# A change to a kernel

A Trainium2 kernel in raw Bass. Each change is traced through the code before it is run; then its result is given, and at the end why.

## The inputs

From the reference program:

~~~python
D_MODEL = 1024
BATCH = 1
SEQ = 1024
DEPTH = 1
CHUNK = 64
Q_BLOCK = 128
SGU_CHUNK = 128
HEAD_DIM = 64
D_ATTN = D_MODEL // 2
N_ATTN_HEADS = D_ATTN // HEAD_DIM
D_SGU = D_MODEL // 2
SGU_GROUP_DIM = 64
N_SGU_GROUPS = D_SGU // SGU_GROUP_DIM
D_MIX = D_ATTN + D_SGU
D_IN = 3 * D_ATTN + N_ATTN_HEADS + 2 * D_SGU
D_FF = -(-8 * D_MODEL // (3 * 256)) * 256
EPS = 1e-6
CTX_LEN = 256
GRID_W = 64
N_HEADS = 16
N_KV_HEADS = 4
GROUP = N_HEADS // N_KV_HEADS
HEAD_DIM_2 = D_MODEL // N_HEADS
ATTN_WIDTH = N_HEADS * HEAD_DIM_2
KV_WIDTH = N_KV_HEADS * HEAD_DIM_2
WINDOW = 128
ROPE_BASE = 10000.0
CONV_WIDTH = D_MODEL
CONV_SIZE = 3
N_EXPERTS = 16
EXPERT_FF = D_MODEL
CAPACITY_FACTOR = 2
N_MOD = 6
IN_WIDTH = ATTN_WIDTH + 2 * KV_WIDTH + 3 * CONV_WIDTH + 2 * D_MODEL
NEG_INF = -1e30
_drawn_inputs = setup_inputs
def setup_inputs(seed=0):
    out = dict(first_inputs(seed))
    for name, value in second_inputs(seed + 1).items():
        if name != "x":
            out[name + "_2"] = value
    return out
def setup_inputs(seed=0):
    import zlib
    import numpy as np
    out = dict(_drawn_inputs(seed))
    spreads = {}
    factors = {'sgu_ln_g': 4.874,
     'sgu_ln_b': 8.0,
     'ctx_2': 20.699,
     'b_mod_2': 3.038,
     'norm1_g_2': 7.39,
     'attn_sink_2': 8.0,
     'norm2_g_2': 51.621,
     'final_norm_g_2': 7.518,
     'c_ctx_2': 5.181,
     'w_proj_attn_2': 3.121}
    for name, (base, spread) in spreads.items():
        noise = np.random.default_rng([zlib.crc32(name.encode()), seed]).standard_normal(out[name].shape)
        drawn = base * np.exp(spread * noise) if base else spread * noise
        out[name] = jnp.asarray(drawn.astype(out[name].dtype))
    for name, factor in factors.items():
        out[name] = (out[name] * factor).astype(out[name].dtype)
    return out
~~~

## The kernel

This version passes the check below. Parts that the changes do not touch are left out, as marked.

~~~python
from contextlib import ExitStack
import numpy as np
import concourse.bass as bass
from concourse import mybir
F32 = mybir.dt.float32
F32R = mybir.dt.float32r
U32 = mybir.dt.uint32
ALU = mybir.AluOpType
ACT = mybir.ActivationFunctionType
AX = mybir.AxisListType
KB = 256
EPS = 1e-6
NEG = -1.0e30
NT = 8
SLAB = 204.25
# ... lines 16 to 22 stand in the diff
    "pool_once": "xt2 gu_sum h_out hx2_last st_sum zmul tn_diff_p y_low_p",
    "rows_dma": "rows_in xrows_in", "grow_dma": "sqrow_a crows_in", "sqrow_dma": "sqrow_b", "x1_dma": "x1_back cx_in",
    "mod_st00": "mod_st00 x2s0", "mod_st01": "mod_st01 x2s1", "mod_st10": "mod_st10 x2s2", "mod_st11": "mod_st11 x2s3",
    "g_st0": "x1s4 x2s4 g_st0", "g_st1": "x1s5 x2s5 g_st1", "g_st2": "x1s6 x2s6 g_st2", "g_st3": "x1s7 x2s7 g_st3",
    "scaled_a": "at_scaled_a zu_scaled_a",
    "scaled_v": "x_scaled at_scaled_v zu_scaled_v xt1_scaled xt1_diff_v",
    "scaled_p": "at_scaled_p xt1_diff_p",
    "high": "x_high at_high zu_high xn2_high h_high md_high tn_high o2_high y_high m2_high xe_high hb_high",
    "low": "x_low at_low zu_low xn2_low h_low o2_low y_low m2_low hb_low xe_low md_low tn_low",
# ... lines 32 to 36 left out
    "pe_route": "a2_turned lg_acc lc_acc x3_turned aff_turned", "act_route": "lg_exp act_table x3T_out_a x3_scaled",
# ... lines 38 to 49 left out
class Marks:
    def __init__(self, new_sem):
        self.new_sem, self.sems, self.count, self.value = new_sem, {}, {}, {}
    def sem(self, name):
        name = SEM_OF.get(name, name)
# ... lines 55 to 57 left out
    def counted(self, name):
        return self.count.get(SEM_OF.get(name, name), 0)
# ... lines 60 to 62 left out
    def then_inc(self, sem, by):
        return self
class Engine:
# ... lines 66 to 68 left out
    def did(self, name, *key):
        return self._counted(name, key, 1)
# ... lines 71 to 74 left out
    def _counted(self, name, key, by):
        m = self.marks
        m.count[SEM_OF.get(name, name)] = m.counted(name) + by
        m.value[(name, *key)] = m.value[(name,)] = m.counted(name)
        return m.sem(name), by
    def wait_ge(self, name, *key):
        m = self.marks
        if self.e is None:
            return
        value = m.value[(name, *key)] if key or name[-1] != "~" else m.counted(name)
        sem = m.sem(name)
        if self.seen.get(sem.name, 0) < value:
            self.e.wait_ge(sem, value)
            self.seen[sem.name] = value
# ... lines 89 to 99 left out
    def matmul(self, o, l, r, first, last, **k):
        return Unsent() if self.e is None else self.e.matmul(o, l, r, start=first, stop=last, **k)
    def transpose(self, o, i, ident):
        return Unsent() if self.e is None else self.e.transpose(o, i, ident)
    def activation(self, o, i, fn, **k):
        return Unsent() if self.e is None else self.e.activation(o, i, fn, **k)
    def tensor_tensor(self, o, a, b, op):
        return Unsent() if self.e is None else self.e.tensor_tensor(o, a, b, op)
    def tensor_scalar(self, o, a, s1, s2, op0, *op1):
        return Unsent() if self.e is None else self.e.tensor_scalar(o, a, s1, s2, op0, *op1)
    def scalar_tensor_tensor(self, o, a, s, b, op0, op1):
        return Unsent() if self.e is None else self.e.scalar_tensor_tensor(out=o, in0=a, scalar=s, in1=b, op0=op0, op1=op1)
    def tensor_tensor_reduce(self, **k):
        return Unsent() if self.e is None else self.e.tensor_tensor_reduce(**k)
    def tensor_tensor_scan(self, *a):
        return Unsent() if self.e is None else self.e.tensor_tensor_scan(*a)
    def tensor_copy(self, o, i):
        return Unsent() if self.e is None else self.e.tensor_copy(o, i)
    def tensor_reduce(self, *a):
        return Unsent() if self.e is None else self.e.tensor_reduce(*a)
    def reciprocal(self, o, i):
        return Unsent() if self.e is None else self.e.reciprocal(o, i)
    def memset(self, o, v):
        return Unsent() if self.e is None else self.e.memset(o, v)
    def affine_select(self, **k):
        return Unsent() if self.e is None else self.e.affine_select(**k)
    def bn_stats(self, o, i):
        return Unsent() if self.e is None else self.e.bn_stats(o, i)
    def bn_aggr(self, o, i):
        return Unsent() if self.e is None else self.e.bn_aggr(o, i)
    def stream_shuffle(self, o, i, order):
        return Unsent() if self.e is None else self.e.stream_shuffle(o, i, order)
    def max(self, o, i):
        return Unsent() if self.e is None else self.e.max(o, i)
# ... lines 134 to 140 left out
        return Unsent() if self.e is None else self.e.dma_start(o, i, accum_op=ALU.add)
# ... lines 142 to 151 left out
def wrows(w, c0, n, k0=0, nk=8):
# ... lines 153 to 155 left out
def half512(h):
    return slice(h * 512, (h + 1) * 512)
# ... lines 158 to 163 left out
):
    ctx = ExitStack()
    with ctx:
# ... lines 167 to 182 left out
        def piece(kb, n, dt):
            at_ = (int(kb * KB), n, dt)
            if at_ not in pieces:
                assert at_[0] + n <= SLAB * KB, (kb, n)
                pieces[at_] = nc.alloc_sbuf_tensor_at(f"m{len(pieces)}", [128, n], dt, offset=base + 4 * at_[0])
            return pieces[at_][:]
# ... lines 189 to 192 left out
        PS = ctx.enter_context(nc.psum_tensor("PS", [128, 8, 512], F32))
# ... lines 194 to 200 left out
        def ar(kb, *dims):
            return shaped(piece(AR0 + kb, int(np.prod(dims)), F32), dims)
        def rr(kb, *dims):
            return shaped(piece(AR0 + kb, int(np.prod(dims)), F32R), dims)
        sil = [ar(152, 512), ar(154, 512)]
# ... lines 206 to 209 left out
        WT = []
# ... lines 211 to 214 left out
        def rows4(w, c0, k0, nk=4, gain=None):
            WT.append(([(whole, wrows(w, c0, 512, k0, nk))], nk, 512, None if gain is None else gain + k0))
        def pair(wa, ca, cb_, gain=None):
# ... lines 218 to 289 left out
        def w_high(act, n):
            if n >= W_END:
                return
            _, nk, cols_, gain = WT[n]
# ... lines 294 to 297 left out
            elif n >= 2:
                act.wait_ge(*w_done.get(n - 2, ("w_low", 0)))
            if gain is None:
                act.activation(H, v, ACT.Copy).then_inc(*act.did("w_high", n))
                return
            act.wait_ge("setup_vec")
            for k in range(nk):
                act.activation(H[:, k, :], v[:, k, :], ACT.Copy, scale=vcol(gain, k, 1)).then_inc(*act.did("w_high", n, k))
            act.named("w_high", n)
        def w_low(dve, n):
            if n >= W_END:
                return
            _, nk, cols_, gain = WT[n]
# ... lines 311 to 337 left out
        def tok_group(pe, n, i, k0, nk, K, lhs, sem, key, freed_by, wk0=0):
# ... lines 339 to 346 left out
        def ps(sem, *key):
            return PS[:, bank_of.get((sem, *key), 0), :]
        def turn4(pe, src, k0, m, sem, key, freed_by):
            b = pe.bank(*freed_by)
            bank_of[(sem, *key)] = b
            for k in range(m):
                t = pe.transpose(PS[:, b, tile128(k)], src[:, tile128(k0 + k)], ident)
            t.then_inc(*pe.did(sem, *key))
        def turned(sem, *key, m=4):
            return ps(sem, *key)[:, 0:m * 128].rearrange("p (k n) -> p k n", n=128)
        ssq, ssum, rs8 = sm(8, 2), sm(8), sm(8)
        one, bfc = sm(1), sm(1)
        def square(act, src, acc, sem, *key, junk=None):
            act.wait_ge("act_junk~")
            act.activation(sil[0] if junk is None else junk, src, ACT.Square, accum_out=acc).then_inc(*act.did("act_junk~", sem, *key))
        def mean_of(dve, ss, n, tag, *key):
            dve.wait_ge("dve_order~")
            dve.tensor_scalar(ss, ss, 1.0 / n, EPS, ALU.mult, ALU.add).then_inc(*dve.did("mean", tag, *key))
        def root_of(act, ss, tag, *key):
            act.wait_ge("mean", tag, *key)
            act.activation(ss, ss, ACT.Sqrt).then_inc(*act.did("root", tag, *key))
        def inverse_of(dve, ss, rs, tag, *key):
            dve.wait_ge("root", tag, *key)
            dve.reciprocal(rs, ss).then_inc(*dve.did("rstd", tag, *key))
        def sums4(dve, h0, two, ss=None, sq=None):
            ss, sq = ssum if ss is None else ss, ssq if sq is None else sq
            s4 = slice(h0, h0 + 4)
            if two:
                dve.tensor_tensor(ss[:, s4], sq[:, s4, 0], sq[:, s4, 1], ALU.add).then_inc(*dve.did("dve_order~"))
            else:
                dve.tensor_copy(ss[:, s4], sq[:, s4, 0]).then_inc(*dve.did("dve_order~"))
# ... lines 378 to 392 left out
        def setup_sp(sp):
            for i in range(NT):
                sp.dma_start(X[:, i, :], x[0, tile128(i), :]).then_inc(*sp.landed(f"x_in{i}", "x"))
# ... lines 396 to 398 left out
        def setup_pool(pool):
            pool.memset(ident, 0.0).then_inc(*pool.did("pool_order~"))
            pool.wait_ge("pool_order~")
            pool.affine_select(out=ident, in_=ident, compare_op=ALU.not_equal, fill=1.0, base=0,
                               pattern=[[-1, 128]], channel_multiplier=1).then_inc(*pool.did("masks", "ident"))
            pool.memset(negm, 0.0).then_inc(*pool.did("pool_order~"))
            pool.wait_ge("pool_order~")
            pool.affine_select(out=negm, in_=negm, compare_op=ALU.is_ge, fill=NEG, base=0,
                               pattern=[[-1, 128]], channel_multiplier=1).then_inc(*pool.did("masks", "negm"))
            pool.memset(one, 1.0).then_inc(*pool.did("masks", "one"))
        def setup_act(act):
            rows = [(mix_norm_g[0], 8), (out_norm_g[0], 8), (ffn_norm_g[0], 8), (c_2[0], 8), (c_ctx_2, 8)]
# ... lines 411 to 417 left out
            act.wait_ge("masks", "one")
            act.activation(tab, one, ACT.Sqrt).then_inc(*act.did("act_table"))
# ... lines 420 to 437 left out
        def x_square(act, i):
            act.wait_ge(f"x_in{i}", "x")
            square(act, X[:, i, :], ssum[:, i:i + 1], "x", i, junk=x_junk)
        def x_highs(act, i):
            for k0 in (0, 4):
                act.wait_ge("x_turned", i, k0)
                act.activation(xh[:, k0:k0 + 4, tile128(i)], turned("x_turned", i, k0), ACT.Copy).then_inc(*act.did("x_high", i, k0))
# ... lines 445 to 449 left out
        def x_scale(dve, j):
            dve.wait_ge("act_junk~", "x", 2 * j + 1)
            mean_of(dve, ssum[:, 2 * j:2 * j + 2], 1024, "x", j)
            inverse_of(dve, ssum[:, 2 * j:2 * j + 2], rs8[:, 2 * j:2 * j + 2], "x", j)
            dve.wait_ge("rstd", "x", j)
            for i in (2 * j, 2 * j + 1):
                dve.tensor_scalar(X[:, i, :], X[:, i, :], rs8[:, i:i + 1], None, ALU.mult).then_inc(*dve.did("x_scaled", i))
        def setup_dve(dve):
            dve.wait_ge("x_in0", "x")
            dve.tensor_tensor_reduce(out=x_junk_v, in0=X[:, 0, :], in1=X[:, 0, :], scale=1.0, scalar=0.0,
                                     op0=ALU.mult, op1=ALU.add, accum_out=ssum[:, 0:1]).then_inc(*dve.did("dve_order~"))
# ... lines 461 to 482 left out
        def setup_pe(pe):
            pe.wait_ge("masks", "ident")
# ... lines 485 to 510 left out
        def q1_evacuate(e, g):
# ... lines 512 to 516 left out
            if e.name == "ACT":
                e.activation(q1_place(g), ps("q1_acc", g), ACT.Copy).then_inc(*e.did("q1_out_a", g))
# ... lines 519 to 554 left out
        def in_act(act):
            w_high(act, W_V)
            act.wait_ge("gate", "min")
            act.activation(fa[0:8], fa[0:8], ACT.Exp).then_inc(*act.did("act_in", "gate_exp"))
            act.wait_ge("act_in", "gate_exp")
            act.activation(fa[0:8], fa[0:8], ACT.Ln, bias=1.0).then_inc(*act.did("act_in", "gate_ln"))
# ... lines 561 to 563 left out
            for i in range(0, NT, 2):
                act.wait_ge("v1_acc", 1, i)
                act.activation(v1[:, i, :], PS[:, i, :], ACT.Copy).then_inc(*act.did("v1_out_a", i))
        def in_dve(dve):
# ... lines 568 to 571 left out
            dve.tensor_scalar(fa[0:8], fz[0:8], -1.0, None, ALU.mult).then_inc(*dve.did("gate", "neg"))
            dve.wait_ge("gate", "neg")
            dve.tensor_tensor(fa[0:8], fa[0:8], fz[0:8], ALU.min).then_inc(*dve.did("gate", "min"))
            w_low(dve, W_V)
            dve.wait_ge("act_in", "gate_ln")
            dve.scalar_tensor_tensor(ctmp[0:8], fz[0:8], 0.0, fa[0:8], ALU.min, ALU.subtract).then_inc(*dve.did("gate", "log"))
            dve.wait_ge("gate", "log")
            dve.wait_ge("masks", "one")
            dve.tensor_tensor_scan(cTk[0:8], one[0:8].to_broadcast([8, 1024]), ctmp[0:8], 0.0, ALU.mult, ALU.add).then_inc(
                *dve.did("gate_c"))
            dve.wait_ge("gate_c")
            dve.tensor_scalar(c8[0:8], cTk[0:8], -8.0, None, ALU.mult).then_inc(*dve.did("gate", "c8"))
# ... lines 584 to 589 left out
        def in_pool(pool):
            pool.wait_ge("gate", "c8")
# ... lines 592 to 702 left out
        def p1_evacuate(e, s, c):
# ... lines 704 to 710 left out
            if e.name == "ACT":
                e.activation(o, p, ACT.Copy).then_inc(*e.did("p1_out_a", s, c))
# ... lines 713 to 722 left out
        def o1_take(act, g):
# ... lines 724 to 726 left out
            act.activation(ot1, PS[:, 7, :], ACT.Copy).then_inc(*act.did("o1_taken", g))
# ... lines 728 to 784 left out
        def attn1_pool(pool):
            for s in range(NS1):
# ... lines 787 to 790 left out
                else:
                    pool.wait_ge(f"cb_in{p % 2}", p)
                    pool.wait_ge("masks", "negm")
# ... lines 794 to 804 left out
        def at_scale(e, i):
            if at_scaler(i) != e.name:
                return
            e.wait_ge("rstd", "at", 0)
            e.wait_ge("rstd", "at", 1)
            if e.name == "ACT":
                e.activation(at8[:, i, :], at8[:, i, :], ACT.Copy, scale=rsa[:, i:i + 1]).then_inc(*e.did("at_scaled_a", i))
# ... lines 812 to 822 left out
        def z_part(pe, s, i, kg):
# ... lines 824 to 830 left out
            t.then_inc(*pe.did("z_acc", s, i, kg))
# ... lines 832 to 860 left out
        def z_act(act):
# ... lines 862 to 874 left out
            for i in range(NT):
                act.wait_ge("at_turned", i)
                act.activation(ma[0][:, :, tile128(i)], turned("at_turned", i), ACT.Copy).then_inc(*act.did("at_high", i))
# ... lines 878 to 882 left out
            for i in range(NT):
                act.wait_ge("z_acc", 1, i, 1)
                act.activation(zu[:, i, :], ps("z_acc", 1, i), ACT.Gelu).then_inc(*act.did("z_out", 1, i))
                if i == 3:
                    act.wait_ge("ws_turned", 0)
                    act.activation(wsT[:, 0:4, :], turned("ws_turned", 0), ACT.Copy).then_inc(*act.did("ws_out_a", 0))
# ... lines 889 to 895 left out
        def z_dve(dve):
            w_low(dve, W_Z + 2)
            o1_scale(dve, 7)
            for h in (1, 0):
                dve.wait_ge("act_junk~", "at", 4 * h + 3)
# ... lines 901 to 913 left out
            dve.tensor_scalar(zr, mvv[:, :, 1], 1.0, EPS, ALU.mult, ALU.add).then_inc(*dve.did("mean", "ln"))
# ... lines 915 to 917 left out
            dve.wait_ge("rstd", "ln")
# ... lines 919 to 928 left out
            dve.tensor_copy(wsT[:, 4:8, :], turned("ws_turned", 4)).then_inc(*dve.did("ws_out_v", 4))
# ... lines 930 to 947 left out
        def merge_pe(pe):
            pe.wait_ge("ws_out_a", 0)
# ... lines 950 to 956 left out
            def wo_group(c, kg, i):
                pe.wait_ge(*(("zu_low", i) if kg else ("at_low", i)))
# ... lines 959 to 985 left out
        def merge_act(act):
# ... lines 987 to 992 left out
            for i in range(0, NT, 2):
                act.wait_ge("rstd", "zu", i // 4)
                act.activation(zu[:, i, :], zu[:, i, :], ACT.Copy, scale=rs8[:, i:i + 1]).then_inc(*act.did("zu_scaled_a", i))
            for i in range(NT):
                act.wait_ge("zu_turned", i)
                act.activation(mz[0][:, :, tile128(i)], turned("zu_turned", i), ACT.Copy).then_inc(*act.did("zu_high", i))
# ... lines 999 to 1726 left out
            dve.scalar_tensor_tensor(q2s[:, s4], q2s[:, s4], 1.0 / 1024, q2e[:, s4], ALU.mult, ALU.add).then_inc(*dve.did("mean", "h2", h))
# ... lines 1728 to 2151 left out
        def st_c11(act, c):
# ... lines 2153 to 2156 left out
            else:
                act.activation(st_dst(c, "11"), ps("st_acc", c, "P2"), ACT.Copy).then_inc(*act.did("st_c11", c))
# ... lines 2159 to 2248 left out
        def residual_norm(dve, i):
            dve.wait_ge("rstd", "x2", 1)
# ... lines 2251 to 2323 left out
        def second_act(act):
# ... lines 2325 to 2328 left out
            act.activation(kc[:, 0, :], ps("kc_acc", 0)[:, 0:256], ACT.Copy).then_inc(*act.did("kc_out_a"))
# ... lines 2330 to 2393 left out
            act.activation(tab, one, ACT.Exp).then_inc(*act.did("act_table"))
# ... lines 2395 to 2552 left out
        def y_high(act, h, k):
# ... lines 2554 to 2562 left out
            act.activation(yh_of(h, k), yl_raw[h][:, k, :], ACT.Copy).then_inc(*act.did("y_high", h, k))
# ... lines 2564 to 2626 left out
        def values2(pe, g):
# ... lines 2628 to 2633 left out
            for n, j in enumerate(ks):
                for a in range(2):
                    vs = slice((2 * pr + a) * 64, (2 * pr + a + 1) * 64)
                    val = vc[:, int(j[1]), vs] if isinstance(j, str) else v2[:, j, vs]
                    rows = PT2[a][:, n, :] if n < 4 else PT5[:, a, :]
# ... lines 2639 to 2661 left out
        def mix_pe(pe):
# ... lines 2663 to 2665 left out
            pe.wait_ge("kc_out_a")
# ... lines 2667 to 2689 left out
        def p2_evacuate(e, s, c):
# ... lines 2691 to 2698 left out
            if e.name == "ACT":
                e.activation(p2_place(s, c), p, ACT.Copy).then_inc(*e.did("p2_out_a", s, c))
            else:
                e.tensor_copy(p2_place(s, c), p).then_inc(*e.did("p2_out_v", s, c))
        def exp2(act, s, a):
# ... lines 2704 to 2709 left out
            act.activation(v, v, ACT.Exp, bias=nms[:, i % 2, h:h + 1], scale=-1.0, accum_out=rsum[:, i % 2, h:h + 1]).then_inc(
                *act.did("s2_exp", s, a))
        def sink_exp(act, g):
            hs = slice(8 * (g % 2), 8 * (g % 2) + 8)
            act.wait_ge("sink_arg", g)
            act.activation(esk[:, hs], esk[:, hs], ACT.Exp).then_inc(*act.did("sink_exp", g))
        def o2_take(act, g):
# ... lines 2717 to 2719 left out
            act.activation(on[g % 2], PS[:, 7, :], ACT.Copy).then_inc(*act.did("o2_taken", g))
# ... lines 2721 to 2742 left out
        def max2(dve, s):
            i, pr, j, heads = step2(s)
            n = 128 * len(keys2(i))
            for a in range(2):
# ... lines 2747 to 2750 left out
                dve.tensor_tensor_reduce(out=S2[s % 3][a][:, 0:n], in0=scores(2 * a)[:, 0:n], in1=(amask if i else amask0)[:, 0:n],
                                         scale=-0.125, scalar=nsink[:, h:h + 1], op0=ALU.add, op1=ALU.min,
                                         accum_out=nms[:, i % 2, h:h + 1]).then_inc(*dve.did("s2_max", s, a))
        def row_sums2(dve, g):
# ... lines 2755 to 2757 left out
            dve.wait_ge("sink_exp", g)
            dve.tensor_tensor(rinv[:, hs], esk[:, hs], rsum[:, i % 2, hs], ALU.add).then_inc(*dve.did("dve_order~"))
            dve.wait_ge("dve_order~")
# ... lines 2761 to 2772 left out
        def mix_dve(dve):
            dve.wait_ge("amask")
            dve.wait_ge("sink_in")
            dve.tensor_scalar(nsink, sinkr, -1.0, None, ALU.mult).then_inc(*dve.did("dve_order~"))
            dve.wait_ge("dve_order~")
# ... lines 2778 to 2862 left out
        def proj_act(act):
            act.wait_ge("pc_acc", 15)
            for h in range(2):
                if h:
                    w_high(act, W_PA + 1)
                for k in range(8):
                    act.wait_ge("o2_out", 8 * h + 6 + k // 4)
                    act.activation(by_tile(oh[:, k, half512(h)]), o2_raw(k, h), ACT.Copy).then_inc(*act.did("o2_high", h, k))
            for n in range(16):
# ... lines 2872 to 2877 left out
                act.activation(m2h[:, n // 2, half512(n % 2)], M_[:, n // 2, half512(n % 2)], ACT.Copy).then_inc(
# ... lines 2879 to 2930 left out
        gated, junk = sil
# ... lines 2932 to 2934 left out
        tab = sm(1)
# ... lines 2936 to 2956 left out
        def x2_tile_load(sp, i):
# ... lines 2958 to 2965 left out
            sp.dma_start(x3b[i % 4], x2_dram[tile128(i), :]).then_inc(*sp.landed(f"x_in{i % 4}", "x2", i))
# ... lines 2967 to 3025 left out
        def out2_act(act):
# ... lines 3027 to 3029 left out
            for what, *part in ROUTE:
                i, *part = part or (0,)
                if what == "out" and part[2] == 8:
                    c = part[0]
                    act.wait_ge("x3_half~", i, c)
                    square(act, x3b[i % 4][:, half512(c)], q3[:, i, c:c + 1], "x3", i, c, junk=junk)
                elif what == "norm":
                    act.wait_ge("mean", "x3", i)
                    act.activation(s3[:, i:i + 1], s3[:, i:i + 1], ACT.Sqrt).then_inc(*act.did("root", "x3", i))
                    if i == 7:
                        act.wait_ge("masks", "one")
                        act.activation(tab, one, ACT.Exp).then_inc(*act.did("act_table"))
                elif what == "turn" and part[0] == 4:
# ... lines 3043 to 3045 left out
                    act.activation(x3T[i % 2][:, 4:8, :], turned("x3_turned", i, 4), ACT.Copy).then_inc(*act.did("x3T_out_a", i, 4))
# ... lines 3047 to 3049 left out
            act.wait_ge("rstd", "x3", 7)
            act.wait_ge(f"xh_st{7 % 3}", 4)
            act.activation(xt3[7 % 3], x3b[7 % 4], ACT.Copy, scale=r3[:, 7:8]).then_inc(*act.did("x3_scaled"))
        def out2_dve(dve):
# ... lines 3054 to 3064 left out
            for what, *part in ROUTE:
                i, *part = part or (0,)
                if what == "out" and part[2] == 8:
# ... lines 3068 to 3073 left out
                    dve.wait_ge(f"x_in{i % 4}", "x2", i)
                    dve.tensor_tensor(xs, xs, gated, ALU.add).then_inc(*dve.did("x3_half~", i, c))
                elif what == "norm":
                    r, x_ = r3[:, i:i + 1], x3b[i % 4]
                    dve.wait_ge("act_junk~", "x3", i, 1)
                    dve.tensor_tensor(s3[:, i:i + 1], q3[:, i, 0:1], q3[:, i, 1:2], ALU.add).then_inc(*dve.did("dve_order~"))
                    mean_of(dve, s3[:, i:i + 1], 1024, "x3", i)
                    inverse_of(dve, s3[:, i:i + 1], r, "x3", i)
                    dve.wait_ge("rstd", "x3", i)
                    if i == 7:
                        continue
# ... lines 3085 to 3088 left out
                    dve.scalar_tensor_tensor(xt3[i % 3], x_, r, A2row, ALU.mult, ALU.mult).then_inc(*dve.did("dve_order~"))
                    dve.wait_ge("dve_order~")
# ... lines 3091 to 3094 left out
                elif what == "turn" and part[0] == 0:
# ... lines 3096 to 3098 left out
                    dve.tensor_copy(x3T[i % 2][:, 0:4, :], turned("x3_turned", i, 0)).then_inc(*dve.did("x3T_out_v", i, 0))
                elif what == "choose":
                    p, l, e = ps("lg_acc", i)[:, 0:16], l3[:, i:i + 1], e3[:, i:i + 1]
                    dve.wait_ge("lg_acc", i)
                    dve.wait_ge("rstd", "x3", i)
# ... lines 3104 to 3106 left out
                    dve.tensor_reduce(l, aff_of(i), AX.X, ALU.max).then_inc(*dve.did("dve_order~"))
                    dve.wait_ge("dve_order~")
                    dve.tensor_scalar(aff_of(i), aff_of(i), l, None, ALU.subtract).then_inc(*dve.did("lg_shifted", i))
                    dve.wait_ge("lg_exp", i)
                    dve.reciprocal(e, e).then_inc(*dve.did("dve_order~"))
                    dve.wait_ge("dve_order~")
                    dve.tensor_scalar(aff_of(i), aff_of(i), e, None, ALU.mult).then_inc(*dve.did("softmax", i))
        def out2_pool(pool):
# ... lines 3115 to 3118 left out
            pool.affine_select(out=jrev, in_=jrev, compare_op=ALU.not_equal, fill=1.0, base=-127,
                               pattern=[[1, 128]], channel_multiplier=1).then_inc(*pool.did("masks", "jrev"))
# ... lines 3121 to 3128 left out
                    pool.wait_ge("pool_order~")
                    pool.tensor_tensor(v, v, sh2row, ALU.add).then_inc(*pool.did("hx2_last"))
                    pool.wait_ge("hx2_last")
                else:
                    pool.wait_ge("hx2", i)
                pool.dma_start(xh_dram[tile128(i), :], xt3[i % 3]).then_inc(*pool.landed(f"xh_st{i % 3}", i))
# ... lines 3135 to 3142 stand in the diff
                elif j >= 0:
                    moe_order.append((what, j, len(EW)))
                    EW += [({"gate": w_exp_gate_2, "up": w_exp_up_2, "down": w_exp_down_2}[what], j, kg) for kg in range(4)]
        NR = 11
        e_places = [0, 8] + [AR0 + 8 * j for j in range(6)] + [AR0 + 140, AR0 + 104, AR0 + 128]
        e_names = ["w_raw0", "w_raw1"] + [f"e_raw{j}" for j in range(2, NR)]
        e_split_places = [32, 16, AR0 + 48, AR0 + 88]
# ... lines 3150 to 3160 stand in the diff
            return ("e_low_p" if n < 4 else "e_low", n)
        def e_load(sp, n):
            if n >= 192:
                return
            if n < 2:
                sp.wait_ge("w_low", W_END - 2 + n)
# ... lines 3167 to 3172 left out
            elif n == 10:
                sp.wait_ge("x3_scaled")
                for s_ in range(4):
                    sp.wait_ge(f"xa_st{s_}")
            elif n > 10:
                sp.wait_ge(*e_low_of(n - NR))
# ... lines 3179 to 3196 stand in the diff
            dve.tensor_tensor(L, e_raw(n), H.bitcast(F32), ALU.subtract).then_inc(*dve.did("e_low", n))
        def e_low_early(pool, n):
            H, L = e_split(n)
            pool.wait_ge("e_high", n)
            pool.tensor_tensor(L, e_raw(n), H.bitcast(F32), ALU.subtract).then_inc(*pool.did("e_low_p", n))
        def router_sp(sp):
            for n in range(8):
                e_load(sp, n)
        def router_pe(pe):
# ... lines 3206 to 3214 left out
            pe.wait_ge("masks", "jrev")
            pe.matmul(PS[:, b, 0:64], jrev, vT, True, True).then_inc(*pe.did("top_reversed"))
        def router_act(act):
            for n in range(4):
                e_high(act, n)
        def router_dve(dve):
            for r_ in range(16):
# ... lines 3222 to 3229 left out
                dve.max(v8, src).then_inc(*dve.did("dve_order~"))
                dve.wait_ge("dve_order~")
                dve.max_index(i8, v8, src).then_inc(*dve.did("dve_order~"))
                if r_ < 15:
                    dve.wait_ge("dve_order~")
                    dve.match_replace(affT[0:32], v8, src, -1.0).then_inc(*dve.did("top", r_))
            dve.wait_ge("dve_order~")
# ... lines 3237 to 3251 left out
            for n in range(4):
                e_low_early(pool, n)
        xg = ar(64, 1024)
        xeh, xel = rr(72, 8, 128), rr(76, 8, 128)
        hb, hbh, hbl = ar(68, 1024), rr(112, 8, 128), rr(116, 8, 128)
        yt = ar(120, 1024)
# ... lines 3258 to 3274 stand in the diff
                if kg == 3:
# ... lines 3276 to 3282 stand in the diff
        def moe_pe(pe):
# ... lines 3284 to 3301 stand in the diff
            pe.wait_ge("xg_in", e)
            for k0 in (0, 4):
                turn4(pe, xg, k0, 4, "xe_turned", (e, k0), ("xe_low", e, k0))
        def turn_x_act(act, e):
            for k0 in (0, 4):
                act.wait_ge("xe_turned", e, k0)
                if e:
                    act.wait_ge("e_out", "up", e - 1, 1)
                act.activation(xeh[:, k0:k0 + 4, :], turned("xe_turned", e, k0), ACT.Copy).then_inc(*act.did("xe_high", e, k0))
        def turn_x_dve(dve, e):
            for k0 in (0, 4):
                dve.wait_ge("xe_high", e, k0)
                dve.tensor_tensor(xel[:, k0:k0 + 4, :], turned("xe_turned", e, k0), xeh[:, k0:k0 + 4, :].bitcast(F32),
                                  ALU.subtract).then_inc(*dve.did("xe_low", e, k0))
# ... lines 3316 to 3322 stand in the diff
                if what == "gate":
                    for c in range(2):
                        act.wait_ge("e_out", "gate", e, c)
                        if e:
                            act.wait_ge("eu_out", e - 1, c)
                        act.activation(sil[c], ps("e_acc", "gate", e, c), ACT.Silu).then_inc(*act.did("eg_out", e, c))
                elif what == "turn_x" and e < 16:
# ... lines 3330 to 3362 stand in the diff
                        dve.wait_ge(f"xa_st{s_}")
                    for c in range(2):
                        dve.wait_ge("e_out", "down", e, c)
                        if e:
# ... lines 3367 to 3372 stand in the diff
            pool.indirect_dma_start(xg, None, xh_dram,
                                    bass.IndirectOffsetOnAxis(ap=idxT[:, e:e + 1].bitcast(U32), axis=0)).then_inc(
                *pool.landed("xg_in", e))
        def moe_pool(pool):
            pool.wait_ge("idx_out")
            for s_ in range(4):
# ... lines 3379 to 3383 left out
            for what, e, n in moe_order:
                if what == "turn_x" and e < 15:
                    gather(pool, e + 1)
                elif what == "down" and e < 15:
# ... lines 3388 to 3390 left out
                    pool.indirect_dma_start(xa_dram, bass.IndirectOffsetOnAxis(ap=idxT[:, e:e + 1].bitcast(U32), axis=0),
                                            yt, None, compute_op=ALU.add).then_inc(*pool.landed("sc_st", e))
        XF = [ar(kb, 1024) for kb in (24, 28, 32, 36, 40, 44, 140, 144)]
        fg, xf_junk, row_junk = ar(80, 1024), ar(124, 1024), ar(136, 1024)
        rows, ssr, rsr = xg, sm(2), sm(1)
        def final_sp(sp):
# ... lines 3397 to 3404 stand in the diff
            for i in range(NT):
                sp.wait_ge("y_out_f", i)
# ... lines 3407 to 3424 stand in the diff
            dve.scalar_tensor_tensor(yt[:, half512(c)], ps("e_acc", "down", 15, c), gates[:, 15:16],
                                     g2row[:, half512(c)], ALU.mult, ALU.mult).then_inc(*dve.did("ey_out", 15, c))
# ... lines 3427 to 3452 stand in the diff
            pool.indirect_dma_start(rows, None, xa_dram,
# ... lines 3454 to 3459 stand in the diff
        def run_sp(sp):
            setup_sp(sp)
            in_sp(sp)
            merge_sp(sp)
            ffn_sp(sp)
# ... lines 3465 to 3585 left out
~~~

## The check

Each version is built for the chip and then run in the instruction-level simulator with its race detector on. The run must end, and the outputs must be finite and agree with the reference within bounds. A version can fail by a data race, a semaphore race, a deadlock, NaN or inf, wrong values, a read of memory that it has not written, or a refusal by the build. The simulator fills memory that was never written with NaN and refuses most reads of bytes that still belong to an earlier tile.

## Change 1, to the kernel above

~~~diff
--- before.py
+++ after.py
@@ -16,7 +16,7 @@
 AR0 = 48
 SHARED = {
     "pe_once": "f_acc vec_turned kc_acc ws_turned sg_acc top_turned top_reversed tn_turned pc_acc",
-    "act_once": "act_in kc_out_a ws_out_a sink_exp",
+    "act_once": "act_in kc_out_a ws_out_a sink_exp rows_out",
     "dve_once": "setup_bs setup_vec gate gate_c kc_out_v ws_masked ws_out_v zb_clear rows_sum rows_gain "
                 "st_sum_v softmax lg_raw lg_shifted lc_out wr_gain sh2_spread a2_cols top top_idf top_taken chosen idx_out "
                 "cx_scaled cx_shifted xt2_scaled x2_last",
@@ -3135,8 +3135,14 @@
         EW, moe_order = [], []
         for e_ in range(16):
             steps = [("gate", e_), ("up", e_), ("turn_x", e_ + 1), ("down", e_ - 1), ("turn_h", e_)]
-            if e_ == 15:
-                steps = [("gate", 15), ("down", 14), ("up", 15), ("turn_h", 15), ("down", 15)]
+            if e_ == 0:
+                steps = [("gate", 0), ("up", 0), ("turn_x", 1)]
+            elif e_ == 1:
+                steps = [("gate", 1), ("turn_h", 0), ("up", 1), ("turn_x", 2), ("down", 0), ("turn_h", 1)]
+            elif e_ == 14:
+                steps = [("gate", 14), ("down", 13), ("up", 14), ("down", 14)]
+            elif e_ == 15:
+                steps = [("gate", 15), ("up", 15), ("down", 15)]
             for what, j in steps:
                 if what in ("turn_x", "turn_h"):
                     moe_order.append((what, j, None))
@@ -3150,11 +3156,6 @@
         def e_raw(n):
             return piece(e_places[n % NR], 2048, F32).rearrange("p (k n) -> p k n", n=1024)
         def e_split(n):
-            if n == 190:
-                return piece(e_places[9], 2048, F32R).rearrange("p (k n) -> p k n", n=1024), piece(
-                    e_places[10], 2048, F32R).rearrange("p (k n) -> p k n", n=1024)
-            if n == 191:
-                n = 190
             s = piece(e_split_places[n % 4], 4096, F32R)
             return tuple(s[:, o:o + 2048].rearrange("p (k n) -> p k n", n=1024) for o in (0, 2048))
         def e_low_of(n):
@@ -3179,18 +3180,16 @@
             w, e, kg = EW[n]
             sp.dma_start(e_raw(n), wrows(w[0, e], 0, 1024, 2 * kg, 2)).then_inc(*sp.landed(e_names[n % NR], "e", n))
         def e_high(act, n):
-            if n >= 192:
+            if n >= 190:
                 return
             act.wait_ge(e_names[n % NR], "e", n)
             if n < 4:
                 act.wait_ge("o2p_acc", 7, 1)
-            elif n == 190:
-                act.wait_ge("e_low", 186)
             else:
-                act.wait_ge(*e_freed(n - 4 - (n == 191)))
+                act.wait_ge(*e_freed(n - 4))
             act.activation(e_split(n)[0], e_raw(n), ACT.Copy).then_inc(*act.did("e_high", n))
         def e_low(dve, n):
-            if n >= 192:
+            if n >= 190:
                 return
             H, L = e_split(n)
             dve.wait_ge("e_high", n)
@@ -3258,17 +3257,26 @@
         def moe_sp(sp):
             for n in range(8, 192):
                 e_load(sp, n)
+        hb_turned_late = ar(118, 4, 128)
+        BY_TILE = [(kg, c) for kg in range(4) for c in range(2)]
+        UP_14 = [(0, 0), (1, 0), (2, 0), (0, 1), (1, 1), (3, 0), (2, 1), (3, 1)]
+        UP_15 = [(0, 0), (1, 0), (2, 0), (0, 1), (3, 0), (1, 1), (2, 1), (3, 1)]
+        DOWN_15 = [(0, 0), (0, 1), (1, 0), (1, 1), (2, 0), (3, 0), (2, 1), (3, 1)]
         def expert_product(pe, n, lhs, what, e, freed_by):
             banks = [pe.bank(freed_by, e, c) for c in range(2)]
             for c in range(2):
                 bank_of["e_acc", what, e, c] = banks[c]
-            last = (what, e) == ("down", 15)
-            for kg, c in [(0, 0), (0, 1), (1, 0), (1, 1), (2, 0), (3, 0), (2, 1), (3, 1)] if last else [
-                    (kg, c) for kg in range(4) for c in range(2)]:
+            order = {("up", 14): UP_14, ("up", 15): UP_15, ("down", 15): DOWN_15}.get((what, e), BY_TILE)
+            for kg, c in order:
+                if what == "gate" and e == 0:
+                    pe.wait_ge("xe_low", e, kg // 2 * 4)
+                if what == "down" and e >= 14 and (e, kg // 2) != (15, 1):
+                    pe.wait_ge("hb_low", e, kg // 2 * 4)
+                if (what, e) == ("down", 15) and kg >= 2:
+                    last_product(pe, n + kg, banks[c], kg, c)
+                    continue
                 H, L = e_split(n + kg)
                 pe.wait_ge(*e_low_of(n + kg))
-                if last:
-                    pe.wait_ge("hb_low", e, kg // 2 * 4)
                 for k in range(2):
                     l = lhs[0][:, 2 * kg + k, :], lhs[1][:, 2 * kg + k, :]
                     t = mm3(pe, PS[:, banks[c], :], l, (H[:, k, half512(c)], L[:, k, half512(c)]), kg + k == 0, kg + k == 4)
@@ -3276,7 +3284,21 @@
                     t.then_inc(*pe.did("e_out", what, e, c))
                 elif c == 1:
                     t.then_inc(*pe.did("e_acc", n + kg))
+                if (what, e, kg, c) == ("up", 15, 1, 1):
+                    turn_h_pe(pe, 15, 0)
+                elif (what, e, kg, c) == ("down", 15, 0, 1):
+                    turn_h_pe(pe, 15, 4)
             w_freed[n + 3] = ("e_out", what, e, 1)
+        def last_product(pe, n, b, kg, c):
+            pe.wait_ge(e_names[n % NR], "e", n)
+            pe.wait_ge("hb_high", 15, 4)
+            for k in range(2):
+                t = pe.matmul(PS[:, b, :], hb_turned_late[:, 2 * kg + k - 4, :], e_raw(n)[:, k, half512(c)], False, kg + k == 4)
+            if kg == 3:
+                t.then_inc(*pe.did("e_out", "down", 15, c))
+        def turn_h_pe(pe, e, k0):
+            pe.wait_ge("eu_out", e, k0 // 4)
+            turn4(pe, hb, k0, 4, "hb_turned", (e, k0), ("hb_high", 15, 4) if (e, k0) == (15, 4) else ("hb_low", e, k0))
         w_freed = {}
         def e_freed(n):
             return w_freed.get(n, ("e_acc", n))
@@ -3284,18 +3306,22 @@
             turn_x_pe(pe, 0)
             for what, e, n in moe_order:
                 if what == "gate":
-                    pe.wait_ge("xe_low", e, 4)
+                    if e:
+                        pe.wait_ge("xe_low", e, 4)
                     expert_product(pe, n, (xeh, xel), "gate", e, "eg_out")
                 elif what == "up":
                     expert_product(pe, n, (xeh, xel), "up", e, "eu_out")
+                    if e == 14:
+                        turn_h_pe(pe, 14, 0)
+                        turn_x_pe(pe, 15)
+                        turn_h_pe(pe, 14, 4)
                 elif what == "turn_x" and e < 16:
                     turn_x_pe(pe, e)
                 elif what == "turn_h":
                     for k0 in (0, 4):
-                        pe.wait_ge("eu_out", e, k0 // 4)
-                        turn4(pe, hb, k0, 4, "hb_turned", (e, k0), ("hb_low", e, k0))
+                        turn_h_pe(pe, e, k0)
                 elif what == "down":
-                    if e < 15:
+                    if e < 14:
                         pe.wait_ge("hb_low", e, 4)
                     expert_product(pe, n, (hbh, hbl), "down", e, "ey_out")
         def turn_x_pe(pe, e):
@@ -3316,7 +3342,34 @@
         def moe_act(act):
             turn_x_act(act, 0)
             for what, e, n in moe_order:
-                if n is not None:
+                if (what, e) == ("up", 14):
+                    for n_ in range(n + 3, n + 6):
+                        e_high(act, n_)
+                    hb_round(act, 14, 0)
+                    e_high(act, n + 6)
+                    hb_round(act, 14, 4)
+                    e_high(act, n + 7)
+                    turn_x_act(act, 15)
+                elif (what, e) == ("down", 14):
+                    for n_ in range(n + 4, n + 7):
+                        e_high(act, n_)
+                elif (what, e) == ("up", 15):
+                    act.wait_ge("eg_out", 15, 1)
+                    act.wait_ge("masks", "one")
+                    act.activation(tab, one, ACT.Sqrt).then_inc(*act.did("act_table"))
+                    e_high(act, n + 3)
+                    final_square(act, 0)
+                    final_square(act, 1)
+                    root_of(act, ssum[:, 0:2], "f", 0)
+                    e_high(act, n + 4)
+                    hb_round(act, 15, 0)
+                    e_high(act, n + 5)
+                    final_square(act, 2)
+                    final_square(act, 3)
+                    root_of(act, ssum[:, 2:4], "f", 1)
+                elif (what, e) == ("down", 15):
+                    hb_round(act, 15, 4)
+                elif n is not None:
                     for n_ in range(n, n + 4):
                         if n_:
                             e_high(act, n_ + 3)
@@ -3330,33 +3383,51 @@
                     turn_x_act(act, e)
                 elif what == "turn_h":
                     for k0 in (0, 4):
-                        act.wait_ge("hb_turned", e, k0)
-                        if e:
-                            act.wait_ge("e_out", "down", e - 1, 1)
-                        act.activation(hbh[:, k0:k0 + 4, :], turned("hb_turned", e, k0), ACT.Copy).then_inc(*act.did("hb_high", e, k0))
+                        hb_round(act, e, k0)
+        def hb_round(act, e, k0):
+            act.wait_ge("hb_turned", e, k0)
+            if e:
+                act.wait_ge("e_out", "down", e - 1, 1)
+            act.activation(hb_turned_late if (e, k0) == (15, 4) else hbh[:, k0:k0 + 4, :], turned("hb_turned", e, k0),
+                           ACT.Copy).then_inc(*act.did("hb_high", e, k0))
         def moe_dve(dve):
             turn_x_dve(dve, 0)
             for what, e, n in moe_order:
-                if n is not None:
+                if (what, e) == ("up", 14):
+                    e_low(dve, n + 3)
+                    e_low(dve, n + 4)
+                    hidden(dve, 14, 0)
+                    hidden(dve, 14, 1)
+                    hb_rest(dve, 14, 0)
+                    e_low(dve, n + 5)
+                    hb_rest(dve, 14, 4)
+                    e_low(dve, n + 6)
+                    e_low(dve, n + 7)
+                    turn_x_dve(dve, 15)
+                elif (what, e) == ("down", 14):
+                    for n_ in range(n + 4, n + 7):
+                        e_low(dve, n_)
+                elif (what, e) == ("up", 15):
+                    e_low(dve, n + 3)
+                    hidden(dve, 15, 0)
+                    e_low(dve, n + 4)
+                    hb_rest(dve, 15, 0)
+                    final_mean(dve, 0)
+                    hidden(dve, 15, 1)
+                    e_low(dve, n + 5)
+                    final_scale(dve, 0)
+                elif n is not None:
                     for n_ in range(n, n + 4):
-                        if n_ and n_ + 3 != 191:
+                        if n_:
                             e_low(dve, n_ + 3)
-                if what == "up":
+                if what == "up" and e < 14:
                     for c in range(2):
-                        dve.wait_ge("e_out", "up", e, c)
-                        dve.wait_ge("eg_out", e, c)
-                        if e:
-                            dve.wait_ge("hb_turned", e - 1, 4)
-                        dve.tensor_tensor(hb[:, half512(c)], ps("e_acc", "up", e, c), sil[c], ALU.mult).then_inc(*dve.did("eu_out", e, c))
+                        hidden(dve, e, c)
                 elif what == "turn_x" and e < 16:
                     turn_x_dve(dve, e)
                 elif what == "turn_h":
                     for k0 in (0, 4):
-                        dve.wait_ge("hb_high", e, k0)
-                        dve.tensor_tensor(hbl[:, k0:k0 + 4, :], turned("hb_turned", e, k0), hbh[:, k0:k0 + 4, :].bitcast(F32),
-                                          ALU.subtract).then_inc(*dve.did("hb_low", e, k0))
-                    if e == 15:
-                        e_low(dve, 191)
+                        hb_rest(dve, e, k0)
                 elif what == "down" and e < 15:
                     dve.wait_ge("grows_in")
                     for s_ in range(4):
@@ -3367,6 +3438,16 @@
                             dve.wait_ge("sc_st", e - 1)
                         dve.scalar_tensor_tensor(yt[:, half512(c)], ps("e_acc", "down", e, c), gates[:, e:e + 1],
                                                  g2row[:, half512(c)], ALU.mult, ALU.mult).then_inc(*dve.did("ey_out", e, c))
+        def hidden(dve, e, c):
+            dve.wait_ge("e_out", "up", e, c)
+            dve.wait_ge("eg_out", e, c)
+            if e:
+                dve.wait_ge("hb_turned", e - 1, 4)
+            dve.tensor_tensor(hb[:, half512(c)], ps("e_acc", "up", e, c), sil[c], ALU.mult).then_inc(*dve.did("eu_out", e, c))
+        def hb_rest(dve, e, k0):
+            dve.wait_ge("hb_high", e, k0)
+            dve.tensor_tensor(hbl[:, k0:k0 + 4, :], turned("hb_turned", e, k0), hbh[:, k0:k0 + 4, :].bitcast(F32),
+                              ALU.subtract).then_inc(*dve.did("hb_low", e, k0))
         def gather(pool, e):
             if e:
                 pool.wait_ge("xe_turned", e - 1, 4)
@@ -3397,8 +3478,6 @@
             sp.wait_ge("hx2_last")
             sp.dma_start(fg, final_norm_g_2.partition_broadcast(128)).then_inc(*sp.landed("fg_in"))
             sp.wait_ge("sc_st", 14)
-            for n in range(181, 192):
-                sp.wait_ge(e_names[n % NR], "e", n)
             for i in range(NT):
                 sp.wait_ge("e_low", 181 + i // 2)
                 sp.dma_start(XF[i], xa_dram[tile128(i), :]).then_inc(*sp.landed(f"x_in{i}", "f"))
@@ -3407,18 +3486,21 @@
                 sp.dma_start(out[0, tile128(i), :], XF[i]).then_inc(*sp.landed("out_st"))
             sp.wait_ge("out_st")
             sp.wait_ge("sc_st", "out")
+        def final_square(act, i):
+            act.wait_ge(f"x_in{i}", "f")
+            square(act, XF[i], ssum[:, i:i + 1], "f", i, junk=xf_junk)
         def final_act(act):
-            act.wait_ge("masks", "one")
-            act.activation(tab, one, ACT.Sqrt).then_inc(*act.did("act_table"))
-            for j in range(4):
-                for i in (2 * j, 2 * j + 1):
-                    act.wait_ge(f"x_in{i}", "f")
-                    square(act, XF[i], ssum[:, i:i + 1], "f", i, junk=xf_junk)
+            for j in (2, 3):
+                final_square(act, 2 * j)
+                final_square(act, 2 * j + 1)
                 root_of(act, ssum[:, 2 * j:2 * j + 2], "f", j)
             for c in range(2):
                 act.wait_ge("row_sum", c)
                 square(act, rows[:, half512(c)], ssr[:, c:c + 1], "r", c, junk=row_junk[:, half512(c)])
-            root_of(act, ssr[:, 0:1], "r")
+            root_of(act, ssr[:, 1:2], "r")
+            act.wait_ge("row_sum", "gain")
+            act.wait_ge("rstd", "r")
+            act.activation(rows[:, 0:512], rows[:, 0:512], ACT.Copy, scale=rsr[:, 0:1]).then_inc(*act.did("rows_out"))
         def last_rows(dve, c):
             dve.wait_ge("e_out", "down", 15, c)
             dve.wait_ge("sc_st", 14)
@@ -3427,26 +3509,35 @@
             dve.wait_ge("ey_out", 15, c)
             dve.wait_ge("xg_in", "rows")
             dve.tensor_tensor(rows[:, half512(c)], rows[:, half512(c)], yt[:, half512(c)], ALU.add).then_inc(*dve.did("row_sum", c))
+        def final_mean(dve, j):
+            i = 2 * j
+            dve.wait_ge("act_junk~", "f", i + 1)
+            mean_of(dve, ssum[:, i:i + 2], 1024, "f", j)
+            inverse_of(dve, ssum[:, i:i + 2], rs8[:, i:i + 2], "f", j)
+        def final_scale(dve, j):
+            dve.wait_ge("fg_in")
+            dve.wait_ge("rstd", "f", j)
+            for t in (2 * j, 2 * j + 1):
+                dve.scalar_tensor_tensor(XF[t], XF[t], rs8[:, t:t + 1], fg, ALU.mult, ALU.mult).then_inc(*dve.did("y_out_f", t))
         def final_dve(dve):
-            dve.wait_ge("fg_in")
-            for j in range(4):
-                i = 2 * j
-                dve.wait_ge("act_junk~", "f", i + 1)
-                mean_of(dve, ssum[:, i:i + 2], 1024, "f", j)
-                inverse_of(dve, ssum[:, i:i + 2], rs8[:, i:i + 2], "f", j)
-                dve.wait_ge("rstd", "f", j)
-                for t in (i, i + 1):
-                    dve.scalar_tensor_tensor(XF[t], XF[t], rs8[:, t:t + 1], fg, ALU.mult, ALU.mult).then_inc(
-                        *dve.did("y_out_f", t))
-                if j == 2:
-                    last_rows(dve, 0)
+            final_mean(dve, 1)
+            final_scale(dve, 1)
+            final_mean(dve, 2)
+            final_scale(dve, 2)
+            last_rows(dve, 0)
+            final_mean(dve, 3)
+            dve.wait_ge("act_junk~", "r", 0)
+            dve.tensor_scalar(ssr[:, 0:1], ssr[:, 0:1], 1.0 / 1024, EPS, ALU.mult, ALU.add).then_inc(*dve.did("dve_order~"))
+            dve.tensor_tensor(rows[:, 0:512], rows[:, 0:512], fg[:, 0:512], ALU.mult).then_inc(*dve.did("row_sum", "gain"))
+            final_scale(dve, 3)
             last_rows(dve, 1)
             dve.wait_ge("act_junk~", "r", 1)
-            dve.tensor_tensor(ssr[:, 0:1], ssr[:, 0:1], ssr[:, 1:2], ALU.add).then_inc(*dve.did("dve_order~"))
-            mean_of(dve, ssr[:, 0:1], 1024, "r")
-            inverse_of(dve, ssr[:, 0:1], rsr, "r")
+            dve.wait_ge("dve_order~")
+            dve.tensor_scalar(ssr[:, 1:2], ssr[:, 1:2], 1.0 / 1024, ssr[:, 0:1], ALU.mult, ALU.add).then_inc(*dve.did("mean", "r"))
+            inverse_of(dve, ssr[:, 1:2], rsr, "r")
             dve.wait_ge("rstd", "r")
-            dve.scalar_tensor_tensor(rows, rows, rsr, fg, ALU.mult, ALU.mult).then_inc(*dve.did("y_out_f", "rows"))
+            dve.scalar_tensor_tensor(rows[:, 512:1024], rows[:, 512:1024], rsr, fg[:, 512:1024], ALU.mult, ALU.mult).then_inc(
+                *dve.did("y_out_f", "rows"))
         def final_pool(pool):
             pool.wait_ge("xe_turned", 15, 4)
             pool.wait_ge("sc_st", 14)
@@ -3454,6 +3545,7 @@
                                     bass.IndirectOffsetOnAxis(ap=idxT[:, 15:16].bitcast(U32), axis=0)).then_inc(
                 *pool.landed("xg_in", "rows"))
             pool.wait_ge("y_out_f", "rows")
+            pool.wait_ge("rows_out")
             pool.wait_ge("out_st")
             pool.indirect_dma_start(out[0], bass.IndirectOffsetOnAxis(ap=idxT[:, 15:16].bitcast(U32), axis=0),
                                     rows, None).then_inc(*pool.landed("sc_st", "out"))
~~~

### Trace

1. The diff, hunk by hunk.
- `SHARED`: `rows_out` joins the `act_once` semaphore.
- `moe_order`: new step lists for e_ 0, 1, 14, 15. `turn_x 15`, `turn_h 14`, `turn_h 15` leave the list.
- `e_split`: special places for 190 and 191 go. `e_high`, `e_low` stop at 190.
- `expert_product`: tile orders UP_14, UP_15, DOWN_15, `hb_low` waits, nested turns. `last_product` uses raw F32 weights and `hb_turned_late` at ar(118).
- `moe_pe`, `moe_act`, `moe_dve`: hand schedules for up 14, down 14, up 15 and down 15, with parts of the final norm moved into up 15.
- `hb_round`, `hidden`, `hb_rest`, `turn_h_pe`: factored out.
- `final_sp`: load waits 181..191 removed. `final_act`, `final_dve`: the final norm restructured, rows finished half on ACT, half on DVE. `final_pool`: waits `rows_out`.

2. Numbering of weights. 192 slices, four per product. From the end: down 15 is 188..191, up 15 184..187, gate 15 180..183, down 14 176..179, up 14 172..175, down 13 168..171, gate 14 164..167. At the start: gate 0 is 0..3, up 0 4..7, gate 1 8..11, up 1 12..15, down 0 16..19.

3. Are all splits issued on ACT? The generic step issues n+3..n+6: gate 14 gives 167..170, down 13 171..174. Up 14 (n=172) gives 175, 176, 177, 178, 179. Down 14 (n=176) gives `range(n + 4, n + 7)` = 180..182. Gate 15 gives 183..186. Up 15 (n=184) gives 187, 188, 189. Nothing is skipped up to 189, and DVE issues the same numbers.

4. Gathers. `what == "turn_x" and e < 15` gathers e+1; the list holds turn_x 1..14, so 2..15 are gathered as before. `turn_x_pe(pe, 15)` sits inside up 14 and waits `xg_in` 15.

5. Accumulation flags under the new orders. UP_14 for c=0 visits kg 0, 1, 2, 3, and so does c=1; UP_15 and DOWN_15 too. `kg + k == 0` is then first and `kg + k == 4` (kg 3, k 1) last in each bank. Each c has its own bank, so the interleaving does not clear the other's bits; the Trainium skill's PSUM page limits a first matmul's clearing to its own bank. `e_acc` at c==1 still follows c==0 of each kg.

6. Up 14 waits. PE (0,0), (1,0), (2,0) need low 172..174, split in the earlier step. `e_high(176)` waits `e_acc` 172, raised at (0,1), which needs only 172. `e_high(177)` waits `e_acc` 173 at (1,1). (3,0) needs low 175, whose high waits `e_out` down 13. DVE does low 175, low 176, then `hidden(14, 0)` on `e_out` up 14 0. `hb_round(14, 0)` follows high 177 on ACT, and `hb_rest(14, 0)` follows it on DVE before low 177. High 178 needs `e_acc` 174 at (2,1), ahead of the turns on PE. No engine waits backwards here.

7. `hb_turned_late` covers AR 118..120; `hbl` is AR 116..120, so it is the second half of `hbl`. Its earlier reader is down 14; `hb_round(15, 4)` waits `("e_out", "down", 14, 1)`. Its reader waits `("hb_high", 15, 4)`. Down 15 with kg<2 reads only `hbl[:, 0:4]`. Ordered, and both operands of the raw product are F32 in SBUF.

8. XF places: AR 24..48 and 140..148 are slots 5, 6, 7, 8, last holding 181..184 (181 % 11 = 5). `sp.wait_ge("e_low", 181 + i // 2)` frees each. Slices 190 and 191 sit in slots 3 and 4 (AR 8..24), outside XF. The removed load waits leave 181..189 to `e_high` and 190, 191 to `last_product`, so each load is still awaited.

9. Up 15 across ACT and DVE: can each reach what the other waits for? n=184 on both. ACT issues, in order:
`e_high(act, n + 3)` (187), `final_square(act, 0)`, `final_square(act, 1)`, `root_of(act, ssum[:, 0:2], "f", 0)`, `e_high(act, n + 4)` (188), `hb_round(act, 15, 0)`.
DVE issues:
`e_low(dve, n + 3)` (187), `hidden(dve, 15, 0)`, `e_low(dve, n + 4)` (188), `hb_rest(dve, 15, 0)`, `final_mean(dve, 0)`.
High 187 waits `e_out` gate 15 1, which arrives. The squares wait `x_in0` and `x_in1` "f", which need `sc_st` 14 and `e_low` 181; both arrive from down 14 and its scatter. So ACT gets to `root_of`.

10. `root_of` does `act.wait_ge("mean", tag, *key)`, key ("f", 0). That mark is made in `mean_of`, called only by `final_mean(dve, 0)`. On DVE this stands after `e_low(dve, 188)`, which does `dve.wait_ge("e_high", n)` with n = 188. That mark is made by ACT's `e_high(act, 188)`, which stands after `root_of`. ACT waits for DVE's mean; DVE waits for ACT's high 188.

11. Could something let either wait pass early? `wait_ge` uses `m.value[(name, *key)]`, the count right after that very increment. Increments of "mean" come from DVE and of "e_high" from ACT, each in program order, and the Trainium skill's PSUM page gives ScalarE and VectorE queues as strict FIFO, so no later instruction overtakes the blocked wait. The bound `n >= 190: return` does not skip 188. A semaphore shared with other names would still need the blocked increment to reach its count. `hb_rest(15, 0)` also needs `hb_round(15, 0)`, likewise behind `root_of`, so a second edge closes the same ring. The cycle is unconditional.

12. What stalls with it: PE finishes up 15 with low 187, but down 15's (0,0) needs low 188 and never starts. SP waits on `y_out_f` 0 and Pool on `y_out_f` "rows".

13. Remaining places. In `final_dve`, `tensor_scalar` adds `ssr[:, 0:1]` behind a `dve_order~` wait. ACT's scaling of the first half waits `row_sum` "gain" and `rstd` "r", and Pool waits both `y_out_f` "rows" and `rows_out`. `rows[:, 0:512]` is multiplied by the gain after `act_junk~` "r" 0, so the square has read it. `bank` is left out; nothing rests on it.

14. Weighing. The one fault found is the ring between ACT's `root_of` and DVE's `e_low(188)`, present on every schedule and met before any output is stored. No earlier refusal or race shows in the printed lines. The forecast is a hang in up 15.

Verdict before the run: it deadlocks (chance of passing: 3 in 100).

### Result

The version deadlocked.

~~~text
DeadlockException: Deadlock detected!
simulate(): machine quiescent with 10 timeline(s) still parked — deadlock:
  Core 0: DVE waits for ACT, ACT waits for DVE.
  Core 0: DVE is stuck at I-11803 (TensorTensor, kernel.py:107): s_e_high (Sem143) is 188 and must be >= 189. ACT I-6282 (Activation, kernel.py:105) would add 1, but comes 2 instructions after I-6279, where ACT is stuck; 1 more instruction would add to it.
  Core 0: ACT is stuck at I-6279 (Activation, kernel.py:105): s_mean (Sem146) is 24 and must be >= 25. DVE I-11807 (TensorScalarPtr, kernel.py:109) would add 1, but comes 2 instructions after I-11803, where DVE is stuck; 4 more instructions would add to it.
  Core 0: PL is stuck at I-2521 (EventSemaphore, just before kernel.py:143): s_y_out_f (Sem178) is 0 and must be >= 9. DVE I-11817 (TensorScalarPtr, kernel.py:111) would add 1, but comes 8 instructions after I-11803, where DVE is stuck; 8 more instructions would add to it.
  Core 0: SP is stuck at I-1357 (DMACopy, kernel.py:139): s_y_out_f (Sem178) is 0 and must be >= 1. DVE I-11817 (TensorScalarPtr, kernel.py:111) would add 1, but comes 8 instructions after I-11803, where DVE is stuck; 8 more instructions would add t
~~~

## Trying a fix

Steps 10 and 11 found this ring: DVE at I-11803 has `s_e_high` 188 of 189, ACT at I-6279 `s_mean` 24 of 25. The message's SP line is cut. The repair must issue `root_of` after `hb_round(act, 15, 0)`; this keeps DVE's order and merely moves ACT's blocking wait.

~~~diff
--- before.py
+++ after.py
@@ -3361,7 +3361,7 @@
                     final_square(act, 0)
                     final_square(act, 1)
-                    root_of(act, ssum[:, 0:2], "f", 0)
                     e_high(act, n + 4)
                     hb_round(act, 15, 0)
+                    root_of(act, ssum[:, 0:2], "f", 0)
                     e_high(act, n + 5)
                     final_square(act, 2)
~~~

High 188 and `hb_round(15, 0)` no longer wait for the mean; PE's turn needs only `hidden(15, 0)`, which DVE issues earlier. DVE then reaches `final_mean(dve, 0)`, and the root follows. `root_of` for "f" 1 waits behind nothing that ACT issues later. Counts and places are unchanged. The risk is a fault in the final norm or in the left-out `bank`, which the hang hid; the printed waits there appear complete, so passing is likelier. Chance of passing: 83 in 100.

The patched version passed the check.

The run confirms the cure in the simulator; the patched version was not run on a chip. The diff's lines stay; ACT's root for `"f", 0` just follows `hb_round(act, 15, 0)`. "The repair must" is too strong: `final_mean(dve, 0)` before `e_low(dve, n + 4)` would also break the ring (not run). "PE's turn needs only `hidden(15, 0)`" omits its bank and PE's products up to (1,1).

## Why change 1 failed

The deciding rule comes from the code: each of the two waits is for the count that one particular increment reaches, only the other engine adds to that count, and each engine runs its list in order. The Trainium skill's PSUM page states strict FIFO for ScalarE and VectorE, so a chip would hang too (not run).

In the kernel before the change the roots stood in `final_act`, behind all the expert work on ACT, and the means stood in `final_dve`.

The trace in hindsight. The forecast before the run was right, and by the true cause. Steps 9 to 11 decided it: both issue lists were written out, and each wait was followed to the increment behind the other engine's block.

Three steps claim too much as worded. Step 10 says `mean_of` is "called only by `final_mean(dve, 0)`"; `x_scale`, `out2_dve` and the other `final_mean` calls use it too. It is true of the mark with key `"f", 0`, which is all the argument needs.

Step 11 says that a semaphore shared with other names would still need the blocked increment. That holds where one engine makes all the increments in order. A wait asks only for at least a count, so an increment from another engine could fill it. Here this does no harm: beyond the missing increments the message counts one more for `s_e_high` and four more for `s_mean`, which are high 189 on ACT and the means `"f"` 1 to 3 and `"r"` on DVE, all behind the blocked waits.

The message confirms the stalls of SP and Pool in step 12. The PE stall there is likely, as the printed part of the message does not show PE. Step 13 says that nothing rests on `bank`, which is not printed. That holds for the ring, but "Each c has its own bank" in step 5 does rest on it; the pass of the patched version found no fault there in the simulator.

To carry over. When work from a later phase is interleaved by hand into the lists of two engines, write both lists side by side and check that no wait on one engine needs an increment that the other issues only after a wait, direct or through a third engine, on a still later instruction of the first. Here the pair was `root_of` before `e_high` 188 and `e_low` 188 before `final_mean`.
